# A change to a kernel

A Trainium2 kernel in raw Bass. Each change is traced through the code before it is run; then its result is given, and at the end why.

## The inputs

From the reference program:

~~~python
D_MODEL = 1024
BATCH = 1
SEQ = 1024
DEPTH = 2
DEC_BATCH = 8
DEC_SEQ = 4
PAST_LEN = 2048
PAGE_SIZE = 128
D_MIX = D_MODEL
H_A = 4
W_A = (3 * D_MIX) // 8
DV_A = W_A // H_A
DK_A = DV_A // 2
CHUNK_A = 128
POOL_WINDOWS = (2, 4, 8, 16)
G_B = 4
W_B = D_MIX // 4
CG_B = W_B // G_B
POOL_HIST = 15
DH_C = 64
W_C = D_MIX - W_A - W_B
H_C = W_C // DH_C
Q_BLOCK = 128
D_FF = 4 * D_MODEL
EPS = 1e-6
FGATE_BIAS_C = 3.0
IN_SIZES = (H_A * DK_A, H_A * DK_A, W_A, H_A, H_A, W_A, W_B, W_C, W_C, W_C, H_C)
N_IN = H_A * DK_A * 2 + W_A * 2 + H_A * 2 + W_B + W_C * 3 + H_C
kernel_name = "hymba_mlstm_pool_fox_decode_step"
_drawn_inputs = setup_inputs
def setup_inputs(seed: int = 0) -> dict:
    key = jax.random.key(seed)
    ks = jax.random.split(key, 26)
    f32 = jnp.float32
    def nrm(k, shape, s):
        return jax.random.normal(k, shape, f32) * s
    n_pages = PAST_LEN // PAGE_SIZE
    n_phys = (5 * DEC_BATCH * n_pages + 3) // 4
    page_table = jax.random.permutation(ks[0], n_phys)[:DEC_BATCH * n_pages].reshape(DEC_BATCH, n_pages).astype(jnp.int32)
    off_fa = col_offset(4)
    off_fc = col_offset(10)
    gate_off = jnp.zeros((N_IN,), f32)
    gate_off = gate_off.at[off_fa:off_fa + H_A].set(jnp.linspace(3.0, 6.0, H_A))
    gate_off = gate_off.at[off_fc:off_fc + H_C].set(FGATE_BIAS_C)
    return {
        "x_prompt": nrm(ks[1], (BATCH, SEQ, D_MODEL), 1.0),
        "x_sample": nrm(ks[2], (DEC_BATCH, DEC_SEQ, D_MODEL), 1.0),
        "c_prompt": nrm(ks[3], (BATCH, D_MODEL), 1.0),
        "c_sample": nrm(ks[4], (DEC_BATCH, D_MODEL), 1.0),
        "cache_k": nrm(ks[5], (DEPTH, n_phys, PAGE_SIZE, H_C, DH_C), 1.0),
        "cache_v": nrm(ks[6], (DEPTH, n_phys, PAGE_SIZE, H_C, DH_C), 1.0),
        "cache_logf": jax.nn.log_sigmoid(nrm(ks[7], (DEPTH, n_phys, PAGE_SIZE, H_C), 1.0) + FGATE_BIAS_C),
        "page_table": page_table,
        "state_C": nrm(ks[8], (DEPTH, DEC_BATCH, H_A, DV_A, DK_A), 0.1),
        "state_n": nrm(ks[9], (DEPTH, DEC_BATCH, H_A, DK_A), 0.1),
        "state_m": nrm(ks[10], (DEPTH, DEC_BATCH, H_A), 0.5),
        "state_pool": nrm(ks[11], (DEPTH, DEC_BATCH, POOL_HIST, W_B), 1.0),
        "w_ada": nrm(ks[12], (DEPTH, D_MODEL, 6 * D_MODEL), 0.5 * D_MODEL ** -0.5),
        "b_ada": nrm(ks[13], (DEPTH, 6 * D_MODEL), 0.02),
        "g_norm1": 1.0 + nrm(ks[14], (DEPTH, D_MODEL), 0.05),
        "g_norm2": 1.0 + nrm(ks[15], (DEPTH, D_MODEL), 0.05),
        "w_in": nrm(ks[16], (DEPTH, D_MODEL, N_IN), D_MODEL ** -0.5),
        "b_in": nrm(ks[17], (DEPTH, N_IN), 0.02) + gate_off[None, :],
        "g_head_a": 1.0 + nrm(ks[18], (DEPTH, H_A, DV_A), 0.05),
        "w_pool": nrm(ks[19], (DEPTH, G_B, CG_B, CG_B), CG_B ** -0.5),
        "s_pool": 1.0 + nrm(ks[20], (DEPTH, W_B), 0.1),
        "w_out": nrm(ks[21], (DEPTH, D_MIX, D_MODEL), D_MIX ** -0.5),
        "w_up": nrm(ks[22], (DEPTH, D_MODEL, D_FF), D_MODEL ** -0.5),
        "w_down": nrm(ks[23], (DEPTH, D_FF, D_MODEL), D_FF ** -0.5),
        "g_final": 1.0 + nrm(ks[24], (D_MODEL,), 0.05),
    }
def setup_inputs(seed=0):
    import zlib
    import numpy as np
    out = dict(_drawn_inputs(seed))
    spreads = {}
    factors = {'cache_logf': 4.945, 'g_head_a': 8.0, 's_pool': 3.16}
    for name, (base, spread) in spreads.items():
        noise = np.random.default_rng([zlib.crc32(name.encode()), seed]).standard_normal(out[name].shape)
        drawn = base * np.exp(spread * noise) if base else spread * noise
        out[name] = __import__('jax').numpy.asarray(drawn.astype(out[name].dtype))
    for name, factor in factors.items():
        out[name] = (out[name] * factor).astype(out[name].dtype)
    return out
~~~

## The kernel

This version passes the check below. Parts that the changes do not touch are left out, as marked.

~~~python
import numpy as np
import concourse.bass as bass
from concourse import mybir
from concourse.alu_op_type import AluOpType as ALU
F32, F32R, I32, BF16 = mybir.dt.float32, mybir.dt.float32r, mybir.dt.int32, mybir.dt.bfloat16
ACT = mybir.ActivationFunctionType
AXX = mybir.AxisListType.X
P = 128
LAYERS, DM, DFF = 2, 1024, 4096
SEQ, NB, NT = 1024, 8, 4
NS = NB * NT
TOK = SEQ + NS
NCH, CW = 3, TOK // 3
KT = DM // P
CH = SEQ // P
TT = CH + 1
HA, DK, DV = 4, 48, 96
HC, DH = 6, 64
HIST = 15
PAGES, PG = 16, 128
PAST = PAGES * PG
# ... lines 22 to 24 left out
QA, KA, VA, GT, OA, U, QC, KC, VC, NF = 0, 2, 4, 7, 8, 11, 13, 16, 19, 22
# ... lines 26 to 32 left out
CONST, NCONST = columns([("ident", P), ("tri", P), ("ones", P), ("head", HC * P), ("pair", 2 * P), ("rep", 32),
# ... lines 34 to 38 left out
def trunk(nc, xT, cT, consts, suffix, params, g_final, w_first, first_params, w_ada, next_params, w_in, w_out, w_ff, state, hist, kv, lfT, pages,
# ... lines 40 to 47 left out
    def tile(name, shape, offset, dt=F32):
        made[name] = made.get(name, 0) + 1
        assert made[name] == 1
        return nc.alloc_sbuf_tensor_at(name, shape, dt, offset=offset)
    ROW = TOK * 4
    con = tile("con", [P, NCONST], region(NCONST * 4))
# ... lines 54 to 62 left out
    T0 = region(4 * ROW + 128)
# ... lines 64 to 67 left out
    F = tile("F", [P, NF, TOK], F0)
# ... lines 69 to 84 left out
    PS = nc.alloc_psum_tensor("PS", [P, 8, 512], F32)
# ... lines 86 to 91 left out
    def c(name, rows=P):
        return con[0:rows, CONST[name]]
# ... lines 94 to 105 left out
        def link(ins):
            n[0] += 1
            ins.then_inc(done, 1)
            eng.wait_ge(done, base + n[0])
# ... lines 110 to 160 left out
    def spread_roots(pe, N):
        pe.wait_ge(N["inverted"], 1)
        for half in range(2):
            for g in (half, 2 + half):
                r = slice(32 * g, 32 * g + 32)
                last = nc.tensor.matmul(PS[:, 6 + g // 2, NQ * half:NQ * (half + 1)], con[r, CONST["head"]][:, 0:P], rr[r, 0:NQ],
                                        start=True, stop=True, skip_group_check=True)
            if half == 0:
                last = nc.tensor.matmul(PS[:, 5, 480:512], con[0:32, CONST["head"]][:, 0:P], rr[0:32, NQ:NQ + NS], start=True, stop=True,
                                        skip_group_check=True)
            last.then_inc(N["spread"], 1)
            pe.wait_ge(N["spread"], half + 1)
# ... lines 173 to 176 left out
    def modulate(act, N, sc, sh):
        for k in range(KT):
# ... lines 179 to 182 left out
            nc.scalar.activation(aH[:, k, 0:SEQ], t[:], ACT.Copy).then_inc(N["high"], 1)
    def scale_rows(dve, N, sc, sh):
        link = chain_on(dve, N["chain"])
        def lower_half(k):
            dve.wait_ge(N["high"], k + 1)
            nc.vector.tensor_tensor(aL[:, k, 0:SEQ], plain[k % 4][:], aH[:, k, 0:SEQ].bitcast(F32), ALU.subtract).then_inc(N["low"], 1)
        def sample_columns():
# ... lines 190 to 196 left out
            nc.vector.tensor_tensor(aL[:, :, SEQ:TOK], few[:], aH[:, :, SEQ:TOK].bitcast(F32), ALU.subtract).then_inc(N["few"], 1)
# ... lines 198 to 208 left out
    def stream(name, source, spot=lambda n: n % 2, home=lambda n: (whi[n % 2], wlo[n % 2]), freed=lambda n: NCH * (n - 1) if n >= 2 else 0, landed_before=0):
        loaded = [sem(f"{name}_loaded{i}") for i in range(2)]
        s = {n: sem(f"{name}_{n}") for n in ("high", "split", "done", "room", "used")}
# ... lines 212 to 218 left out
        def split_high(pool, n):
# ... lines 220 to 222 left out
            nc.gpsimd.tensor_copy(home(n)[0][:], raw[spot(n)][:]).then_inc(s["high"], 1)
        def split_low(dve, n):
            wh, wl = home(n)
            dve.wait_ge(s["high"], n + 1)
            nc.vector.tensor_tensor(wl[:], raw[spot(n)][:], wh[:].bitcast(F32), ALU.subtract).then_inc(s["split"], 1)
        return s, load, split_high, split_low
    def part_product(p, part, k, high, low, home=None):
# ... lines 230 to 234 left out
    def panel(pe, s, n, high, low, beside=None, after=None):
# ... lines 236 to 246 left out
    def panel_by_tile(pe, s, n, high, low, tile_ready, beside=None, after=None):
# ... lines 248 to 295 left out
    with nc.Block() as block:
        @block.sync
        def _(sp):
# ... lines 299 to 311 left out
            sp.dma_start(con[:], consts).then_inc(i_con, 16)
# ... lines 313 to 370 left out
        def _(pe):
            def rows(i):
# ... lines 373 to 396 left out
            for i in range(BLOCKS):
                rows(i)
# ... lines 399 to 460 left out
        S = {}
        at = base
        for key, n in (("sums0", 2 * CW), ("sums1", CW), ("square0", 2 * CW), ("square1", 2 * CW), ("roots0", CW // 2), ("roots1", CW // 4)):
# ... lines 464 to 474 left out
    def phase_norm(S, N, first, dest, sc, sh):
# ... lines 476 to 488 left out
        def spread(pe, ph):
            w = WIDE[ph] // 4
            pe.wait_ge(N["inverted"], first + ph + 1)
            for half in range(2):
                for g in (half, 2 + half):
                    r = slice(32 * g, 32 * g + 32)
                    out = PS[:, 3 + g // 2, w * half:w * half + w] if ph == 0 else PS[:, 6 + g // 2, P + w * half:P + w * half + w]
                    last = nc.tensor.matmul(out, con[r, CONST["head"]][:, 0:P], S[f"roots{ph}"][r, :], start=True, stop=True, skip_group_check=True)
                last.then_inc(N["spread"], 1)
                pe.wait_ge(N["spread"], 2 * (first + ph) + half + 1)
# ... lines 499 to 513 left out
        def high(act, ph, k):
            act.wait_ge(N["scaled"], KT * (first + ph) + k + 1)
            nc.scalar.activation(dh[:, k, prompt(ph)], buffer(ph, k)[:, 0:tokens(ph)], ACT.Identity, bias=mod[:, sh + k, 0:1]).then_inc(N["high"], 1)
        def low(dve, ph, k):
            dve.wait_ge(N["high"], KT * (first + ph) + k + 1)
            r = prompt(ph)
            nc.vector.scalar_tensor_tensor(dl[:, k, r], buffer(ph, k)[:, 0:tokens(ph)], mod[:, sh + k, 0:1], dh[:, k, r].bitcast(F32),
                                           ALU.add, ALU.subtract).then_inc(N["low"], 1)
        def samples(dve, link):
# ... lines 523 to 530 left out
            nc.vector.tensor_tensor(dl[:, :, SEQ:TOK], few_[:], dh[:, :, SEQ:TOK].bitcast(F32), ALU.subtract).then_inc(N["few"], 1)
# ... lines 532 to 540 left out
        return sums, spread, root, invert, scale, high, low, finish
    ORDER = PANEL_ROWS
    NPAN = len(ORDER)
    START = 9
    UNITS = [(ch, P) for ch in range(CH)] + [(CH, NS)]
    row_at = lambda r: F0 + r * ROW
    vC = tile("vC", [P, TT, HC * DH], aH0 + 13984)
# ... lines 548 to 553 stand in the diff
    w2, w4, w8 = [tile(f"window{i}", [P, TOK], row_at(18 + i)) for i in range(3)]
    ext = tile("ext", [P, 2, NB, HIST + NT], row_at(21))
    e2 = [tile(f"e{i}", [P, NB, HIST + NT], row_at(21) + 1216 + 640 * i) for i in range(4)]
    tail = tile("tail", [P, 2, HIST], row_at(21) + 1216 + 4 * 640)
    unit0 = row_at(VC)
    qz = tile("qz", [P, 2, 2, P], unit0)
    qs = [tile(f"qs{i}", [P, 2, P], unit0 + 2048 + 1024 * i) for i in range(2)]
    vA = [tile(f"vA{i}", [P, HA, DV + 1], unit0 + 4096 + 1568 * i) for i in range(2)] + [tile("vAs", [P, HA, DV + 1], T0 + 3 * ROW + 2048)]
    num = [tile(f"num{i}", [P, HA, DV + 1], unit0 + 7232 + 1568 * i) for i in range(2)] + [tile("nums", [P, HA, DV + 1], T0 + 2 * ROW + 1792)]
    wK = [tile("wK", [P, 2 * P], unit0 + 10368), tile("wKs", [P, 2 * P], T0 + 2 * ROW + 512)]
# ... lines 564 to 569 left out
    heads = [tile("heads", [P, HA, DV], kept0 + 2208), tile("headss", [P, HA, DV], T0 + 3 * ROW)]
    assert 2208 + 1536 <= 4096
    C0 = tile("C0", [P, 2 * NB, DV + 1], F0)
    wKb = tile("wKb", [P, NB, 2 * P], row_at(KA))
    qB = tile("qB", [P, HA, NB * (NS + NT)], T0 + ROW)
    qss = tile("qss", [P, 2, NS], T0 + 2 * ROW + 1536)
    def projection(l):
# ... lines 577 to 587 left out
        S = {n: sem(f"unit_{n}") for n in names}
# ... lines 589 to 593 left out
        Z = F[:, GT, :]
        ada_loaded = [sem(f"ada_loaded{i}") for i in range(3)]
        ada_rows, ada_taken, ada_folded, ada_moved, ada_clean = (sem(f"ada_{n}") for n in ("rows", "taken", "folded", "moved", "clean"))
# ... lines 597 to 610 left out
        with nc.Block() as block:
            @block.sync
            def _(sp):
# ... lines 614 to 616 left out
                with nc.allow_non_contiguous_dma(reason="rows of 15"):
# ... lines 618 to 648 left out
                sp.dma_start(o_k[bass.ds(l, 1)].rearrange("a p b n -> (a p) b n"), F[:, KC:KC + 3, :]).then_inc(late_store, 16)
# ... lines 650 to 655 left out
                sp.dma_start(o_v[bass.ds(l, 1)].rearrange("a p b n -> (a p) b n"), F[:, VC:VC + 3, :]).then_inc(row_store, 16)
                sp.wait_ge(late_store, 64)
            @block.gpsimd
            def _(pool):
# ... lines 660 to 665 left out
                if begun:
                    pool.sem_inc(s["high"], 2)
# ... lines 668 to 674 left out
                pool.wait_ge(s["high"], 3)
                pool.wait_ge(s["room"], NCH)
                nc.gpsimd.tensor_copy(F[32:32 + HA, GT, :], F[96:96 + HA, QA, :]).then_inc(gated, 1)
                pool.wait_ge(gated, 1)
                nc.gpsimd.tensor_copy(F[0:HA, GT, :], F[32:32 + HA, QA, :]).then_inc(gated, 1)
                pool.wait_ge(gated, 2)
                pool.wait_ge(s["room"], 2 * NCH)
                nc.gpsimd.tensor_copy(F[64:64 + HC, GT, :], F[32:32 + HC, QA + 1, :]).then_inc(gated, 1)
# ... lines 683 to 706 left out
            def _(pe):
# ... lines 708 to 751 left out
                        last = nc.tensor.matmul(PS[0:n, 4, h * P:h * P + n], con[0:HA, CONST["head"]][:, h * P:h * P + n],
                                                Mrow[0:HA, t0:t0 + n], start=True, stop=True)
# ... lines 754 to 862 left out
                nc.tensor.matmul(PS[:, 6, 0:3 * P], ident, con[:, CONST["head"]][:, 0:3 * P], start=True, stop=True).then_inc(ada_clean, 1)
# ... lines 864 to 889 left out
            def _(act):
                def emptied(n, part):
                    r = ORDER[n]
                    act.wait_ge(s["done"], NCH * n + part + 1)
                    nc.scalar.activation(F[:, r, part * CW:(part + 1) * CW], PS[:, part, 0:CW], ACT.Sigmoid if OA <= r < OA + 3 else ACT.Identity,
                                         scale=con[:, CONST["scale"].start + r:CONST["scale"].start + r + 1],
                                         bias=par[:, PARAM["b_in"].start + r:PARAM["b_in"].start + r + 1]).then_inc(s["room"], 1)
                def emptied_first(n):
                    r = ORDER[n]
                    act.wait_ge(s["done"], 5 + n)
                    nc.scalar.activation(three(F[:, r, :]), banks(n), ACT.Identity, scale=con[:, CONST["scale"].start + r:CONST["scale"].start + r + 1],
                                         bias=par[:, PARAM["b_in"].start + r:PARAM["b_in"].start + r + 1]).then_inc(s["room"], NCH)
                def pool_moved(j):
                    act.wait_ge(pooled, j + 1)
                    nc.scalar.activation(three(F[:, U + j, :]), PS[:, 3:6, 0:CW], ACT.Identity, scale=par[:, PARAM["pool"]][:, j:j + 1]).then_inc(mixed_pool, 1)
                def query(u):
# ... lines 906 to 910 left out
                    for e in range(2):
                        r = slice(64 * e, 64 * e + 64)
                        last = nc.scalar.activation(qz[r, :, e, 0:n], F[r, QA:QA + 2, ch * P:ch * P + n], ACT.Copy)
# ... lines 914 to 1009 left out
            def _(dve):
                link = chain_on(dve, chain)
                def log_forget():
                    dve.wait_ge(logs_done, 3)
                    link(nc.vector.tensor_scalar(lf[:], Z, 0.0, None, ALU.min))
                    link(nc.vector.tensor_tensor(lf[:], lf[:], logs[:], ALU.subtract))
# ... lines 1016 to 1024 left out
                    link(nc.vector.tensor_tensor(R3[0:HA, :], F[0:HA, GT, :], Brow[0:HA, :], ALU.subtract))
                def maxima():
                    g = R3[0:HA, :]
                    dve.wait_ge(rows_done, 1)
                    link(nc.vector.tensor_tensor_scan(F[0:HC, GT, 0:SEQ], Mrow[0:HC, 0:SEQ], LC[0:HC, 0:SEQ], 0.0, ALU.mult, ALU.add))
                    link(nc.vector.tensor_tensor_scan(Mrow[0:HA, 0:SEQ], g[:, 0:SEQ], g[:, 0:SEQ], 0.0, ALU.max, ALU.max))
                    m0 = par[0:HA, PARAM["m0"]]
                    for t in range(NT):
# ... lines 1033 to 1038 stand in the diff
                    link(nc.vector.tensor_tensor(w[:, 0:SEQ].rearrange("p (b t) -> p b t", b=CH), pro(R3), end(pro(Mrow), CH, P), ALU.subtract))
                    nc.vector.tensor_tensor(w[:, SEQ:TOK].rearrange("p (b t) -> p b t", b=NB), sam(R3), end(sam(Mrow), NB, NT),
                                            ALU.subtract).then_inc(rows_done, 1)
                    link(nc.vector.tensor_scalar(arow[0:HA, 0:P], Mrow[0:HA, 0:P], -1.0, None, ALU.mult))
                    link(nc.vector.tensor_tensor(pro(arow)[:, 1:CH], pro(Mrow)[:, 0:CH - 1, P - 1:P].to_broadcast([HA, CH - 1, P]),
                                                 pro(Mrow)[:, 1:CH], ALU.subtract))
                    nc.vector.tensor_tensor(sam(arow), per_token(m0), sam(Mrow), ALU.subtract).then_inc(rows_done, 1)
                def window(dst, src, step, rows, n):
                    link(nc.vector.tensor_copy(dst[rows, 0:step], src[rows, 0:step]))
                    link(nc.vector.tensor_tensor(dst[rows, step:n], src[rows, step:n], src[rows, 0:n - step], ALU.add))
                def window_ext(dst, src, step, first, rows):
                    link(nc.vector.tensor_tensor(dst[rows, :, first:], src[rows, :, first:], src[rows, :, first - step:HIST + NT - step], ALU.add))
                def averages(j):
                    if j == 0:
                        dve.wait_ge(s["room"], 4 * NCH)
                        dve.wait_ge(pool_load, 32)
                        for i in range(2):
                            link(nc.vector.tensor_copy(ext[:, i, :, HIST:], F[:, U + i, SEQ:TOK].rearrange("p (b t) -> p b t", b=NB)))
                        nc.vector.tensor_copy(tail[:], F[:, U:U + 2, SEQ - HIST:SEQ]).then_inc(tails, 1)
                    u, ue = F[:, U + j, :], ext[:, j]
# ... lines 1059 to 1073 left out
                    for rows, w, we in parts:
                        wd = con[rows, CONST["width"]][:, j:j + 1]
                        cnt = con[rows, CONST["count"]][:, 16 * j:16 * j + 16]
                        link(nc.vector.tensor_tensor(w[rows, 0:16], w[rows, 0:16], cnt, ALU.mult))
                        link(nc.vector.scalar_tensor_tensor(ubar[j][rows, 0:SEQ], w[rows, 0:SEQ], wd, u[rows, 0:SEQ], ALU.mult, ALU.subtract))
                        link(nc.vector.scalar_tensor_tensor(ubar[j][rows, SEQ:TOK].rearrange("p (b t) -> p b t", b=NB),
                                                            we[rows, :, HIST:], wd, ue[rows, :, HIST:], ALU.mult, ALU.subtract))
                    dve.sem_inc(averaged, 1)
                def clip(u):
# ... lines 1083 to 1087 left out
                    for h in range(HA):
                        last = nc.vector.tensor_scalar(E[u % 2][0:n, h * P:h * P + n], PS[0:n, 4, h * P:h * P + n],
                                                       cols[0:n, ch, 0, h:h + 1], 0.0, ALU.subtract, ALU.max)
                    last.then_inc(S["clipped"], 1)
                def keys(u):
# ... lines 1093 to 1100 left out
                    if u == CH:
# ... lines 1102 to 1104 left out
                        m_ = con[0:n, CONST["batch"]].rearrange("p (b o) -> p b o", o=1).to_broadcast([n, NB, 2 * P])
                        last = nc.vector.tensor_tensor(wKb[0:n], k_, m_, ALU.mult)
                    last.then_inc(S["keys"], 1)
                def scale_query(u):
# ... lines 1109 to 1111 left out
                    if u < CH:
                        nc.vector.tensor_tensor(qs[u % 2][:], F[:, QA:QA + 2, ch * P:ch * P + n], f_, ALU.mult)
                        nc.vector.tensor_copy(alast[:, :, ch:ch + 1], f_[:, :, n - 1:n]).then_inc(S["scaled"], 1)
                        return
                    link(nc.vector.tensor_tensor(qss[:], F[:, QA:QA + 2, SEQ:TOK], f_[:, :, 0:NS], ALU.mult))
# ... lines 1117 to 1125 left out
                def weigh(u):
# ... lines 1127 to 1130 left out
                    if u == CH:
                        m_ = con[0:n, CONST["block"]].rearrange("p (o t) -> p o t", o=1).to_broadcast([n, HA, NS])
# ... lines 1133 to 1179 left out
                def join(u):
                    ch, n = UNITS[u]
                    dve.wait_ge(S["heads"], u + 1)
                    for j in range(3):
                        last = nc.vector.tensor_scalar(F[:, VA + j, ch * P:ch * P + n], PS[:, 3 if u == CH else 4, j * P:j * P + n],
                                                       par[:, PARAM["head"]][:, j:j + 1], None, ALU.mult)
# ... lines 1186 to 1205 left out
                for n in range(START, NPAN):
# ... lines 1207 to 1230 left out
                    if u == CH + 1:
                        dve.wait_ge(S["joined"], CH)
                        for j in range(3):
                            link(nc.vector.tensor_tensor(F[:, OA + j, 0:SEQ], F[:, OA + j, 0:SEQ], F[:, VA + j, 0:SEQ], ALU.mult))
# ... lines 1235 to 1240 left out
                link(nc.vector.tensor_tensor(F[:, OA:OA + 3, SEQ:TOK], F[:, OA:OA + 3, SEQ:TOK], F[:, VA:VA + 3, SEQ:TOK], ALU.mult))
# ... lines 1242 to 1245 left out
    MIX = (OA, OA + 1, OA + 2, U, U + 1, QC, QC + 1, QC + 2)
    PAIRS, QW = HC // 2, PAST // 4 + NT
    GP = 4
    STEPS = PAGES // GP
    VC0 = F0 + VC * ROW
    Fb = tile("Fb", [P, 2, SEQ], VC0)
# ... lines 1252 to 1258 stand in the diff
    KVp = [tile(f"KVp{i}", [P, 2 * HC * DH], a) for i, a in enumerate(kv0)]
    RING = len(kv0) // GP
    D0 = aH0 + 2 * 3072
    LFb = [tile(f"LFb{i}", [P, QW], D0 + 2080 * i) for i in range(3)]
    picked = tile("picked", [P, HC, DH], D0 + 6240)
    lowest = tile("lowest", [P, 4, 2], D0 + 7776)
# ... lines 1265 to 1270 left out
    T1 = T0 + ROW
    Qb = tile("Qb", [P, NB, 3, 32], T1)
    PTs = [tile(f"PTs{i}", [P, GP, P], T1 + 3072 + 2048 * i) for i in range(2)]
    PN = tile("PN", [P, NB, NS], T1 + 7168)
    PTn = [tile(f"PTn{i}", [NS, P], T1 + 8192 + 512 * i) for i in range(2)]
    OsB = tile("OsB", [P, NB, DH], T1 + 9216)
    Sel = tile("Sel", [P, NB, HC * NT], T1 + 11264)
    cum = tile("cum", [HC, NB, NT], T1 + 12032)
    share = tile("share", [NB, P], T1 + 12160)
# ... lines 1280 to 1285 stand in the diff
    chunks = lambda u: units[u][1] // 4 + 1
    LAST = 3 * NB - 1
    assert LAST + 2 == NU + 1
    slots = []
    def page_number(sp, n):
        return sp.value_load(ptab[0:1, n:n + 1], min_val=0, max_val=kv.shape[1] - 1)
    first_numbers = {}
# ... lines 1293 to 1295 left out
    def slot_table():
        def take(key, owner):
            slots.append((key, owner))
        for i in range(NU + 2):
            if i < NU and i % CH == 0:
                for half in range(2):
                    for e in range(2):
                        take(("forget", i // CH, e, half), "act" if e else "dve")
# ... lines 1304 to 1320 left out
            if i >= LAST:
                take((("stats",), ("weights",), ("picked",))[i - LAST], "dve")
    slot_table()
    index = {key: i for i, (key, _) in enumerate(slots)}
    emptied = [sum(o == owner for _, o in slots[:i + 1]) for i, (_, owner) in enumerate(slots)]
    bank = {key: 4 + i % 4 for i, (key, _) in enumerate(slots)}
    piece = {}
    for u in range(NU):
        for e in range(2):
            for a in range(chunks(u)):
                piece[u, e, a] = len(piece)
# ... lines 1332 to 1338 stand in the diff
        lfl = [sem(f"fox_sums{i}") for i in range(3)]
        kvl = [sem(f"fox_kv{i}") for i in range(RING)]
        hp = lambda e: slice(64 * e, 64 * e + 64)
        def is_full(eng, key):
            eng.wait_ge(S["filled"], index[key] + 1)
        def is_empty(eng, key):
# ... lines 1345 to 1349 left out
        with nc.Block() as block:
            @block.sync
            def _(sp):
                def sums_of(b):
                    rows = past_sums[bass.ds(l, 1), :, b].rearrange("a r (o n) -> (a r) o n", o=1).to_broadcast([32, NT, PAST // 4])
                    sp.dma_start(LFb[b % 3][:, 0:QW - NT], rows).then_inc(lfl[b % 3], 16)
# ... lines 1356 to 1362 left out
                for i in range(STEPS, NB * STEPS):
                    b, step = divmod(i, STEPS)
                    if step == 0 and b >= 3:
                        is_full(sp, ("past turned", b - 3))
# ... lines 1367 to 1369 left out
                    if i >= RING:
                        sp.wait_ge(S["past_mixed"], i - RING + 1)
                    for n in pages_of(i):
                        page_in(sp, l, n, numbers[n])
                is_full(sp, ("turned", NU - 2, 1, chunks(NU - 2) - 1))
                for n in range(2):
# ... lines 1376 to 1381 stand in the diff
                nc.gpsimd.memset(LFn[:], BIG).then_inc(S["zero"], 1)
                nc.gpsimd.memset(PN[:], 0.0).then_inc(S["zero"], 1)
                nc.gpsimd.tensor_copy(cum[:], LC[0:HC, SEQ:TOK].rearrange("p (b t) -> p b t", b=NB)).then_inc(S["cumulated"], 1)
                pool.wait_ge(S["zero"], 3)
                for j in range(3):
                    for e in range(2):
                        r = hp(e)
                        h = 2 * j + e
                        nc.gpsimd.tensor_copy(Qb[r, :, j, h * NT:(h + 1) * NT], F[r, QC + j, SEQ:TOK].rearrange("p (b t) -> p b t", b=NB))\
# ... lines 1391 to 1398 left out
                for i in range(NU):
                    b, part = divmod(i, 3)
                    if i == 0:
                        is_empty(pool, ("new",))
                        fill(0)
                    if part == 0:
                        pool.wait_ge(S["past_exp"], b + 1)
# ... lines 1406 to 1411 stand in the diff
                    nc.gpsimd.tensor_copy(whi[n][:], raw[n][:]).then_inc(out_high, 1)
# ... lines 1413 to 1424 stand in the diff
                        pe.wait_ge(S["low"], 2 * i)
                    n = (qb + 1) * P
                    for half in range(qb // 4 + 1):
                        m = min(512, n - 512 * half)
                        for e in range(2):
                            nc.tensor.matmul(PS[:, 2 * e + half, 0:m], F[hp(e), QC + j, qb * P:(qb + 1) * P],
                                             F[hp(e), KC + j, 512 * half:512 * half + m], start=True, stop=half < qb // 4)
                    if i == 0:
                        pe.wait_ge(S["masks"], 2)
                    for e in range(2):
                        nc.tensor.matmul(PS[:, 2 * e + qb // 4, m - P:m], one_hot[:], future[:], start=False, stop=True).then_inc(S["qk"], 1)
                def turn(u):
                    for e in range(2):
                        pe.wait_ge(S["exp"], 2 * u + e + 1)
                        for a in range(chunks(u)):
                            key = ("turned", u, e, a)
                            has_room(pe, key)
                            for k in range(4 * a, min(4 * a + 4, units[u][1] + 1)):
                                last = nc.tensor.transpose(PS[:, bank[key], (k % 4) * P:(k % 4 + 1) * P], Trow[u % 2][e][:, k * P:(k + 1) * P], ident)
                            last.then_inc(S["filled"], 1)
                def mixed(u):
# ... lines 1446 to 1448 left out
                    if u + 1 < NU:
                        turn_inverse(u + 1, bank[key])
                    if (u + 2) % 3 == 1 and (u + 2) // 3 < NB:
                        new_turned((u + 2) // 3, bank[key])
                    for k in range(qb + 1):
                        for e in range(2):
                            if k % 4 == 0:
                                is_empty(pe, ("turned", u, e, k // 4))
                            last = nc.tensor.matmul(PS[hp(e), bank[key], 0:P], vC[:, k, (2 * j + e) * DH:(2 * j + e + 1) * DH],
                                                    PT[piece[u, e, k // 4] % 6][:, k % 4, :], start=k == 0, stop=k == qb, skip_group_check=True)
                    last.then_inc(S["filled"], 1)
                def new():
# ... lines 1461 to 1464 left out
                    nc.tensor.matmul(PS[96:128, bank[key], 0:NS], con[0:HC, CONST["rep"]], cum[:].rearrange("p b t -> p (b t)"),
                                     start=True, stop=False, skip_group_check=True)
                    for b in range(NB):
                        for j in range(3):
                            last = nc.tensor.matmul(PS[96:128, bank[key], NT * b:NT * b + NT], Qb[:, b, j, :],
                                                    F[:, KC + j, SEQ + NT * b:SEQ + NT * b + NT], start=False, stop=j == 2, skip_group_check=True)
                    last.then_inc(S["filled"], 1)
                def scores(b):
                    key = ("scores", b)
                    has_room(pe, key)
                    for step in range(STEPS):
                        i = b * STEPS + step
                        pe.wait_ge(kvl[i % RING], 16 * GP * (i // RING + 1))
                        for j in range(3):
                            for q in range(GP):
                                last = nc.tensor.matmul(PS[32 * q:32 * q + 32, bank[key], step * PG:(step + 1) * PG], Qb[:, b, j, :],
                                                        KVp[GP * (i % RING) + q][:, j * PG:(j + 1) * PG],
                                                        start=j == 0, stop=j == 2, skip_group_check=True)
                    last.then_inc(S["filled"], 1)
                def past_turned(b):
# ... lines 1485 to 1487 left out
                    for step in range(STEPS):
                        last = nc.tensor.transpose(PS[:, bank[key], step * P:(step + 1) * P], LFb[b % 3][:, step * PG:(step + 1) * PG], ident)
                    last.then_inc(S["filled"], 1)
                    if b == 0:
                        key = ("new turned", b)
                        has_room(pe, key)
                        turn_inverse(0, bank[key])
                        new_turned(b, bank[key]).then_inc(S["filled"], 1)
# ... lines 1496 to 1503 left out
                def past_mixed(b):
# ... lines 1505 to 1507 left out
                    for step in range(STEPS):
                        i = b * STEPS + step
                        for q in range(GP):
                            last = nc.tensor.matmul(PS[32 * q:32 * q + 32, bank[key], 0:HC * DH], PTs[b % 2][:, step, 32 * q:32 * q + 32],
                                                    KVp[GP * (i % RING) + q][:, HC * DH:2 * HC * DH], start=step == 0,
                                                    stop=step == STEPS - 1 and q < GP - 1, skip_group_check=True)
                        last.then_inc(S["past_mixed"], 1)
                    pe.wait_ge(S["new_out"], b + 1)
                    nc.tensor.matmul(PS[96:128, bank[key], 0:HC * DH], PTn[b % 2][:, 96:128], vC[0:NS, CH, :], start=False, stop=True,
                                     skip_group_check=True).then_inc(S["filled"], 1)
                def turn_stats():
# ... lines 1519 to 1521 left out
                    nc.tensor.transpose(PS[0:NB, bank[key], 0:P], low[:, 0:NB], ident)
                    nc.tensor.transpose(PS[0:NB, bank[key], P:2 * P], low[:, NB:2 * NB], ident).then_inc(S["filled"], 1)
                def turn_weights():
                    key = ("weights",)
                    has_room(pe, key)
                    pe.wait_ge(S["weights"], 1)
                    nc.tensor.transpose(PS[:, bank[key], 0:NB], share[:], ident[0:NB, 0:NB]).then_inc(S["filled"], 1)
                def pick():
                    key = ("picked",)
                    has_room(pe, key)
                    pe.wait_ge(S["selected"], NB + 1)
                    for b in range(NB):
                        for e in range(2):
                            sel = Sel[:, b, :].rearrange("p (j e t) -> p e j t", j=3, e=2)[:, e]
                            last = nc.tensor.matmul(PS[hp(e), bank[key], 12 * b:12 * b + 12], OsB[:, b, :], sel,
                                                    start=True, stop=True, skip_group_check=True)
                    last.then_inc(S["filled"], 1)
                for i in range(NU + 2):
                    if i < NU:
                        if i % CH == 0:
                            forget(i // CH)
                        query_key(i)
                    b, part = divmod(i, 3)
                    if b < NB and part == 2:
                        past_mixed(b)
# ... lines 1547 to 1562 left out
            def turned_copy(eng, copy, name, u):
                for e in range(2):
                    for a in range(chunks(u)):
                        key = ("turned", u, e, a)
                        if slots[index[key]][1] == name:
                            is_full(eng, key)
                            at_ = piece[u, e, a]
                            if at_ >= 6:
                                is_full(eng, ("mixed", piece_user[at_ - 6]))
                            m = min(4, units[u][1] + 1 - 4 * a)
                            copy(PT[at_ % 6][:, 0:m, :], PS[:, bank[key], 0:m * P].rearrange("p (k n) -> p k n", k=m)).then_inc(S[name], 1)
            @block.vector
            def _(dve):
                link = chain_on(dve, S["chain"])
                def forget(j):
                    for half in range(2):
# ... lines 1579 to 1584 left out
                        nc.vector.tensor_copy(Fb[:, 0, half * 512:(half + 1) * 512], PS[:, bank[key], :]).then_inc(S["dve"], 1)
# ... lines 1586 to 1624 left out
                def mixed(u):
# ... lines 1626 to 1633 left out
                    nc.vector.tensor_tensor(F[:, QC + j, qb * P:(qb + 1) * P], PS[:, bank[key], 0:P], norms[u % 2][:], ALU.mult).then_inc(S["dve"], 1)
                def past_mixed(b):
                    key = ("past mixed", b)
                    is_full(dve, key)
                    if b:
                        dve.wait_ge(S["selected"], b)
# ... lines 1640 to 1643 left out
                    nc.vector.tensor_reduce(OsB[:, b, :], picked[:].rearrange("p h d -> p d h"), axis=AXX, op=ALU.add).then_inc(S["selected"], 1)
                def gather_stats():
                    key = ("stats",)
                    is_full(dve, key)
                    nc.vector.tensor_copy(both[:], PS[0:NB, bank[key], 0:2 * P].rearrange("p (a n) -> p a n", a=2)).then_inc(S["dve"], 1)
                    is_empty(dve, key)
                    link(nc.vector.tensor_reduce(top[:], both[:, 0, :].rearrange("p (q r) -> p r q", q=4), axis=AXX, op=ALU.min))
                    nc.vector.tensor_tensor(four(share[:]), wide_top, four(both[:, 0, :]), ALU.subtract).then_inc(S["gap"], 1)
                    dve.wait_ge(S["share"], 1)
# ... lines 1653 to 1655 left out
                    nc.vector.tensor_tensor(four(share[:]), four(share[:]), wide_top, ALU.mult).then_inc(S["weights"], 1)
                def pick_weights():
# ... lines 1658 to 1661 left out
                    nc.vector.tensor_tensor(Sel[:], k_, w_, ALU.mult).then_inc(S["selected"], 1)
                    dve.wait_ge(S["selected"], NB + 1)
# ... lines 1664 to 1671 left out
                for i in range(NU + 2):
# ... lines 1673 to 1681 left out
                    if i == 1:
                        is_full(dve, ("new turned", 0))
                        new_turned(0, bank["new turned", 0])
                        take_inverse(0, bank["new turned", 0]).then_inc(S["dve"], 1)
# ... lines 1686 to 1698 left out
                    if i == LAST + 2:
                        is_full(dve, ("mixed", max(u for at_, u in enumerate(piece_user) if at_ % 6 < 2)))
                        dve.wait_ge(out_high, 1)
                        nc.vector.tensor_tensor(wlo[0][:], raw[0][:], whi[0][:].bitcast(F32), ALU.subtract).then_inc(out_split, 1)
                        picked_out()
            @block.scalar
            def _(act):
                copy = lambda out, in_: nc.scalar.activation(out, in_, ACT.Copy)
                def forget(j):
                    for half in range(2):
# ... lines 1709 to 1714 left out
                        copy(Fb[:, 1, half * 512:(half + 1) * 512], PS[:, bank[key], :]).then_inc(S["act"], 1)
# ... lines 1716 to 1725 left out
                def past_turned(b):
# ... lines 1727 to 1730 left out
                    copy(PTs[b % 2][:], PS[:, bank[key], :].rearrange("p (k n) -> p k n", k=GP)).then_inc(S["act"], 1)
                for i in range(NU + 2):
# ... lines 1733 to 1745 left out
                    if i == LAST:
                        act.wait_ge(S["gap"], 1)
                        nc.scalar.activation(share[:], share[:], ACT.Exp).then_inc(S["share"], 1)
    def out_and_mlp(l):
# ... lines 1750 to 1781 left out
        reload, high, late_high, mixed, chain, residual, stored = (sem(f"out_{n}") for n in
# ... lines 1783 to 1788 left out
        ada_rows, ada_taken, ada_folded, ada_moved, ada_clean, nxt_loaded = (sem(f"ada_{n}") for n in ("rows", "taken", "folded", "moved", "clean", "next"))
# ... lines 1790 to 1795 left out
        with nc.Block() as block:
# ... lines 1797 to 1823 left out
            def _(pool):
                def mix_high(part, k):
                    nc.gpsimd.tensor_copy(hH[:, k, cut(part)], F[:, MIX[k], cut(part)]).then_inc(late_high, 1)
# ... lines 1827 to 1926 left out
            def _(act):
# ... lines 1928 to 1969 left out
                for k in range(KT):
                    nc.scalar.activation(hH[:, k, cut(0)], F[:, MIX[k], cut(0)], ACT.Copy).then_inc(high, 1)
# ... lines 1972 to 1991 left out
            def _(dve):
# ... lines 1993 to 2005 left out
                def mix_low(part, k):
                    if part:
                        dve.wait_ge(late_high, KT * (part - 1) + k + 1)
                    else:
                        dve.wait_ge(high, k + 1)
                    nc.vector.tensor_tensor(hL[:, k, cut(part)], F[:, MIX[k], cut(part)], hH[:, k, cut(part)].bitcast(F32), ALU.subtract).then_inc(mixed, 1)
# ... lines 2012 to 2044 left out
                def by_phases(run):
                    _, _, _, invert, scale, _, low, _ = (mid, end)[run]
                    final = run and last_layer
                    rows = final_rows(0)
                    for ph in range(2):
                        for j in range(KT):
# ... lines 2051 to 2056 left out
                            for k in beside:
                                next(rows) if final else scale(dve, 0, k)
# ... lines 2059 to 2081 left out
                for g in range(FF_GROUPS):
                    for j in range(KT):
# ... lines 2084 to 2091 left out
                        nc.vector.tensor_tensor(aL[:, j, :], t, aH[:, j, :].bitcast(F32), ALU.subtract).then_inc(s["used"], 1)
# ... lines 2093 to 2124 left out
def input_columns():
# ... lines 2126 to 2132 left out
    for t, o, n in ((OA, 5, 384), (VA, 2, 384), (U, 6, 256), (QC, 7, 384), (KC, 8, 384), (VC, 9, 384)):
# ... lines 2134 to 2136 left out
    return idx
def constants():
    c = np.zeros((P, NCONST), np.float32)
    p, n = np.arange(P)[:, None], np.arange(P)[None]
    c[:, CONST["ident"]] = p == n
    c[:, CONST["tri"]] = np.where(n > p, BIG, 0)
    c[:, CONST["ones"]] = 1.0 / DM
# ... lines 2144 to 2149 stand in the diff
        c[h, at:at + 64] = 1
    t = np.arange(NS)[None]
    c[:, CONST["block"]] = p // NT == t // NT
    c[:, CONST["later"]] = np.where(np.arange(NT)[None] > p % NT, BIG, 0)
    c[:, CONST["batch"]] = p // NT == np.arange(NB)[None]
    for j in range(2):
        w = np.where(p < 64, (2, 8)[j], (4, 16)[j])
        t = np.arange(16)[None]
        c[:, CONST["count"].start + 16 * j:CONST["count"].start + 16 * j + 16] = w / np.minimum(w, t + 1)
        c[:, CONST["width"].start + j] = 1 / w[:, 0]
    s = np.ones(NF)
    s[KA:KA + 2] = DK ** -0.5
    s[QC:QC + 3] = -DH ** -0.5
    c[:, CONST["scale"]] = s
    c[:, CONST["eps"]] = EPS
    c[:, CONST["fold"]] = p % 32 == np.arange(9)[None]
    c[:, CONST["own"]] = (p % 32) // NT == np.arange(HC)[None]
    c[:, CONST["pick"]] = p % 32 == np.arange(HC * NT)[None]
# ... lines 2168 to 2171 left out
def kernel(**a):
# ... lines 2173 to 2176 left out
    rows = np.concatenate([a["x_prompt"].reshape(SEQ, DM), a["x_sample"].reshape(NS, DM)])
# ... lines 2178 to 2184 left out
    for name, v in (("b_in", b_in), ("b_ada", a["b_ada"]), ("g2", a["g_norm2"]),
                    ("head", a["g_head_a"].reshape(L, -1)), ("pool", a["s_pool"])):
# ... lines 2187 to 2207 left out
    ins = {
        "xT": feature_major(rows), "cT": feature_major(np.concatenate([a["c_prompt"], a["c_sample"]])),
# ... lines 2210 to 2251 left out
~~~

## The check

Each version is built for the chip and then run in the instruction-level simulator with its race detector on. The run must end, and the outputs must be finite and agree with the reference within bounds. A version can fail by a data race, a semaphore race, a deadlock, NaN or inf, wrong values, a read of memory that it has not written, or a refusal by the build. The simulator fills memory that was never written with NaN and refuses most reads of bytes that still belong to an earlier tile.

## Change 1, to the kernel above

~~~diff
--- before.py
+++ after.py
@@ -548,6 +548,8 @@
     small0 = aH0 + 13984 + TT * HC * DH * 4
     R3, Brow, mtrow, logs, lf = [tile(name, [P, TOK], row_at(r)) for r, name in enumerate(("R3", "Brow", "mtrow", "logs", "lf"), QC)]
     LC, Mrow, arow = [tile(name, [P, TOK], T0 + r * ROW) for r, name in enumerate(("LC", "Mrow", "arow"))]
+    forget_parts = tile("forget_parts", [P, TOK], row_at(GT), F32R)
+    forget_high = tile("forget_high", [P, TOK], row_at(QC + 4), F32R)
     E = [tile(f"E{s}", [P, 4 * P], T0 + 3 * ROW + 2048 * s) for s in range(2)]
     mid_rows = tile("mid_rows", [P, 3 * P], T0 + 3 * ROW)
     ubar = [tile(f"ubar{j}", [P, TOK], row_at(16 + j)) for j in range(2)]
@@ -1033,6 +1035,11 @@
                         before = m0 if t == 0 else sam(Mrow)[:, :, t - 1]
                         link(nc.vector.tensor_tensor(sam(Mrow)[:, :, t], before, sam(R3)[:, :, t], ALU.max))
                     link(nc.vector.tensor_tensor(mtrow[0:HA, :], Brow[0:HA, :], Mrow[0:HA, :], ALU.add))
+                    whole, high = F[0:HC, GT, 0:SEQ], forget_high[0:HC, 0:SEQ]
+                    link(nc.vector.tensor_copy(high, whole))
+                    link(nc.vector.tensor_tensor(forget_parts[32:32 + HC, 0:SEQ], whole, high.bitcast(F32), ALU.subtract))
+                    link(nc.vector.memset(forget_parts[0:32, 0:SEQ].bitcast(F32), 0.0))
+                    link(nc.vector.tensor_copy(forget_parts[0:HC, 0:SEQ], high.bitcast(F32)))
                     def end(view, n, width):
                         return view[:, :, width - 1:width].to_broadcast([HA, n, width])
                     w = R3[32:32 + HA, :]
@@ -1252,7 +1259,6 @@
     Trow = [[tile(f"Trow{s}{e}", [P, SEQ], W0 + 4096 * (2 * s + e)) for e in range(2)] for s in range(2)]
     PT = [tile(f"PT{i}", [P, 4, P], a) for i, a in enumerate([W0 + 16384 + 2048 * i for i in range(4)] + [VC0 + 8192, VC0 + 10240])]
     assert 8192 + 4096 <= 3 * ROW
-    Frow = F[0:HC, GT, 0:SEQ]
     early = (15, 16, 17, 18, 20)
     kv0 = [small0 + 3072 * i for i in early + tuple(i for i in range(22) if i not in early)] + [aH0 + 3072 * i for i in range(2)]
     assert small0 + 22 * 3072 + 1600 <= F0 + GT * ROW
@@ -1280,6 +1286,7 @@
     LFn = tile("LFn", [P, NB, NT], T0 + 4 * ROW)
     one_hot = tile("one_hot", [P, P], T0, BF16)
     future = tile("future", [P, P], T0 + 256, BF16)
+    row_spread = tile("row_spread", [32 + HC, 2 * P], T0 + 512, F32R)
     norms = [tile(f"norms{i}", [P, P], T0 + 2112 + 512 * i) for i in range(2)]
     units = [(j, qb) for j in range(PAIRS) for qb in (0, 7, 2, 5, 1, 6, 3, 4)]
     NU = len(units)
@@ -1332,7 +1339,7 @@
     piece_user = [u for u, e, a in piece]
     def attention(l):
         names = ("filled", "act", "dve", "qk", "low", "exp", "inverted", "new_out", "chain", "zero", "query", "cumulated", "fill", "min", "past_exp", "pad",
-                 "past_mixed", "gap", "share", "weights", "selected", "masks")
+                 "past_mixed", "gap", "share", "weights", "selected", "masks", "rows")
         S = {n: sem(f"fox_{n}") for n in names}
         values_out = sem("in_rows_out")
         out_loaded, out_high, out_split = [sem(f"ff_loaded{n}") for n in range(2)], sem("ff_high"), sem("ff_split")
@@ -1376,6 +1383,12 @@
                     sp.dma_start(raw[n][:], w_out[l * KT + n]).then_inc(out_loaded[n], 16)
             @block.gpsimd
             def _(pool):
+                def spread_rows(j):
+                    if j:
+                        for e in range(2):
+                            is_full(pool, ("forget", j - 1, e, 1))
+                    nc.gpsimd.tensor_copy(row_spread[:], c("head", 32 + HC)[:, 2 * j * P:(2 * j + 2) * P]).then_inc(S["rows"], 1)
+                spread_rows(0)
                 nc.gpsimd.tensor_copy(one_hot[:], ident).then_inc(S["masks"], 1)
                 nc.gpsimd.tensor_copy(future[:], c("tri")).then_inc(S["masks"], 1)
                 nc.gpsimd.memset(Qb[:], 0.0).then_inc(S["zero"], 1)
@@ -1406,6 +1419,8 @@
                         nc.gpsimd.tensor_copy(PN[:, b, NT * b:NT * b + NT], LFb[b % 3][:, QW - NT:QW]).then_inc(S["pad"], 1)
                     if part == 1 and b + 1 < NB:
                         fill(b + 1)
+                    if i in (2, CH + 2):
+                        spread_rows(i // CH + 1)
                 for n in range(2):
                     pool.wait_ge(out_loaded[n], 16)
                     is_full(pool, ("turned", NU - 1, n, chunks(NU - 1) - 1))
@@ -1413,12 +1428,13 @@
             @block.tensor
             def _(pe):
                 def forget(j):
+                    pe.wait_ge(S["rows"], j + 1)
                     for half in range(2):
                         for e in range(2):
                             key = ("forget", j, e, half)
                             has_room(pe, key)
-                            nc.tensor.matmul(PS[:, bank[key], :], con[0:HC, CONST["head"]][:, (2 * j + e) * P:(2 * j + e + 1) * P],
-                                             F[0:HC, GT, half * 512:(half + 1) * 512], start=True, stop=True).then_inc(S["filled"], 1)
+                            nc.tensor.matmul(PS[:, bank[key], :], row_spread[:, e * P:(e + 1) * P], forget_parts[0:32 + HC, half * 512:(half + 1) * 512],
+                                             start=True, stop=True).then_inc(S["filled"], 1)
                 def query_key(i):
                     j, qb = units[i]
                     if i:
@@ -2144,6 +2160,7 @@
     c[::32, CONST["head"].start:CONST["head"].start + P] = 1
     for h in range(HC):
         c[h, CONST["head"].start + h * P:CONST["head"].start + (h + 1) * P] = 1
+        c[32 + h, CONST["head"].start + h * P:CONST["head"].start + (h + 1) * P] = 1
         c[h, CONST["rep"].start + h * NT:CONST["rep"].start + (h + 1) * NT] = 1
     for h in range(HA):
         at = CONST["pair"].start + (h // 2) * P + 64 * (h % 2)
~~~

### Trace

1. The hunks in order.
- a. Two float32r tiles: `forget_parts` over F row `GT` (7), `forget_high` over row `QC + 4` (17), the bytes of `lf`.
- b. In `maxima` on VectorE: four linked instructions on those tiles, reading `F[0:HC, GT, 0:SEQ]`.
- c. The name `Frow` is removed.
- d. Tile `row_spread`, [38, 256] float32r, at `T0 + 512`.
- e. Semaphore `rows`.
- f. GpSimd `spread_rows(0)` at the head of the attention block.
- g. `spread_rows(1)` and `spread_rows(2)` at i = 2 and i = 10.
- h. `forget(j)` on TensorE waits on `rows` and multiplies `row_spread` by `forget_parts[0:38]`.
- i. Constant `head`: rows 32 to 37 get ones in block h.

2. Hunk b, the operands of the subtract. The line is `tensor_tensor(forget_parts[32:32 + HC, 0:SEQ], whole, high.bitcast(F32), ALU.subtract)`. Both SBUF inputs start at partition 0 and the output starts at 32. The Trainium skill, "VectorE: DVE Perf Modes", says the compiler refuses a `tensor_tensor` whose SBUF inputs start on different partitions, and ties the hang to inputs in different quadrants. These inputs start together, so neither case arises. The start partitions used are 0 and 32, both quadrant boundaries. Each of the four instructions goes through `link`, which waits for completion. The memset therefore zeroes partitions 0 to 5 only after the subtract has read `whole`, and the last copy refills them from `high`.

3. Hunk b, who else uses those bytes? `lf` is written and read in `log_forget`, earlier on VectorE through `link`. `maxima` also waits `dve.wait_ge(rows_done, 1)`. Other readers of `lf`, and the panel that later fills F row 17 (`KC + 1`), are in left-out lines. Row `GT`: ScalarE's reads of `Z` precede `dve.wait_ge(logs_done, 3)`, and VectorE's `F[0:HA, GT, :]` read is linked. Partitions 64 to 69 of `GT` are untouched, since the new writes cover 0 to 37. In attention, `forget_parts[0:38, 0:1024]` is read under its own name: 0 to 31 come from the memset and copy, 32 to 37 from the subtract. All read bytes are written.

4. Hunk b, the memset's dtype. The memset writes through `.bitcast(F32)`, and partitions 6 to 31 keep that write when the float32r matmul reads them. The other producers write the float32r view directly. Does the build accept a float32r matmul operand produced as plain fp32? The Trainium skill does not say. The question stays open as a risk.

5. Hunk d, bytes. `ROW` = 1056 × 4 = 4224. `row_spread` takes 256 × 4 = 1024 bytes, `T0` + 512 to 1536. `future` ends at 512 and `norms0` starts at 2112, so no attention tile overlaps. It does lie over `LC` (`T0` + 0 to 4224), columns 128 to 383. In attention GpSimd reads only `LC[0:HC, SEQ:TOK]`, bytes 4096 to 4224, outside the new tile. The prompt columns of `LC` were consumed by the scan in the projection block. For the sample columns this suspicion closes on the byte ranges.

6. Hunks e to h, counts. `PAIRS` = 3, `NU` = 24. `forget` runs at i = 0, 8, 16 and waits `rows` ≥ 1, 2, 3. GpSimd increments before its loop, at i = 2 (`2 // 8 + 1` = 1) and at i = 10 (`10 // 8 + 1` = 2): three increments by one engine. Overwrite of `row_spread`: `spread_rows(1)` waits `is_full` on `("forget", 0, e, 1)`, slots 2 and 3, so `filled` ≥ 3 and ≥ 4, which is the completion of all four matmuls of j = 0. For j = 2 the same wait covers the four of j = 1. Increment 2 therefore follows TensorE's wait for 1, and increment 3 follows its wait for 2, so each wait has one satisfying increment. How `sem` resets a name for the second layer is left out.

7. A cycle? `spread_rows(0)` waits on nothing new. GpSimd at i = 2 needs `forget(0)`, done at TensorE's i = 0, and has passed only `past_exp` ≥ 1 at i = 0. TensorE needs it at i = 8. GpSimd at i = 10 has passed `past_exp` ≥ 4 (i = 9, b = 3) and needs `forget(1)` from TensorE's i = 8. TensorE needs it at i = 16, after `past_mixed(3)` at i = 11, which comes after batch 3's exponentials. GpSimd's steps run ahead of TensorE's waits in each case.

8. Hunk h, shapes and values. The stationary operand is [38, 128] and the moving one [38, 512], both from partition 0, into one bank with `start=True`. Block h = 2j + e of `head` must select rows h and 32 + h. For h ≥ 1, rows h and 32 + h are one and the rest zero. For h = 0, `c[::32, head block 0] = 1` gives rows 0 and 32, as hunk i would. Rows 6 to 31 are zero on both sides and finite. The sum is high + low = `whole`, up to float32r rounding of the small remainder.

9. Hunk i, other readers of `head`. The constant is shared, so each printed reader is checked.
- `spread_roots` and `spread` use `con[r, CONST["head"]][:, 0:P]`, block 0 on 32-row groups. Hunk i writes block 0 only at row 32, already one. Rows 33 to 37 change only in blocks 1 to 5. Unaffected.
- Line 751 uses `con[0:HA, ...]`, rows 0 to 3, which are unchanged.
- `nc.tensor.matmul(PS[:, 6, 0:3 * P], ident, con[:, CONST["head"]][:, 0:3 * P], start=True, stop=True).then_inc(ada_clean, 1)` copies blocks 0 to 2 on all partitions into bank 6. Partition 33, columns 128 to 255, and partition 34, columns 256 to 383, now hold 1 instead of 0. Does anything consume those values? The content was already a non-zero pattern (ones on rows 0, 32, 64, 96, 1, 2), and the semaphore is named `ada_clean`, which fits a rewrite of the bank with finite data rather than a value in use. The readers are left out, so the printed lines show no wrong value from it.

10. Hunk c. No printed line uses `Frow`. The old `forget` spelled out `F[0:HC, GT, ...]`, and that read is replaced.

11. Hunk f, neighbours on GpSimd. The copy reads `con` in SBUF on partitions 0 to 37 and writes the same partitions. The next instructions write `one_hot` and `future`, different bytes, and read only `con`. No cross-core read of fresh data arises.

12. Weighing. No printed line gives a certain fault. The open risks, in the order met, are a build refusal of the fp32 memset under a float32r operand (step 4), an unseen access to row 17 or `GT` against the new VectorE writes (step 3), and the changed bank 6 content (step 9). The riskiest new access that the printed lines decide is the overwrite of `row_spread`, closed by `is_full(pool, ("forget", j - 1, e, 1))` and `pe.wait_ge(S["rows"], j + 1)`. The version is expected to pass.

Verdict before the run: it passes the check (chance of passing: 62 in 100).

### Result

The version passed the check. It also gave the right result on a Trainium2 chip.

## Why change 1 passed

A near version read memory that it had not written, or went out of bounds:

~~~text
RuntimeError: Attempt to read data for sbuf tensor forget_parts_509 (id: 117) accessed memory that's potentially conflicting with
  - F_59 (line 51, 
~~~

From that version to this one:

~~~diff
--- before.py
+++ after.py
@@ -1039,4 +1039,5 @@
                     link(nc.vector.tensor_copy(high, whole))
                     link(nc.vector.tensor_tensor(forget_parts[32:32 + HC, 0:SEQ], whole, high.bitcast(F32), ALU.subtract))
+                    link(nc.vector.memset(forget_parts[0:32, 0:SEQ].bitcast(F32), 0.0))
                     link(nc.vector.tensor_copy(forget_parts[0:HC, 0:SEQ], high.bitcast(F32)))
                     def end(view, n, width):
~~~

The matmul in `forget` reads `forget_parts[0:32 + HC, half * 512:(half + 1) * 512]`, partitions 0 to 37. The tile lies over row `GT` of `F`. The subtract writes `forget_parts[32:32 + HC, 0:SEQ]`, 6 partitions, and the last copy writes `forget_parts[0:HC, 0:SEQ]`, 6 more. The 26 partitions 6 to 31 are written under the new name only by `nc.vector.memset(forget_parts[0:32, 0:SEQ].bitcast(F32), 0.0)`.

The near version lacks that line. Those 26 partitions then still belong to `F`, which fits the message: a read of `forget_parts_509` conflicting with `F_59`. The printed part of the message names no instruction; the matmul is the only printed read of the tile, so it is likely the one refused. The deciding rule is the simulator's, seen in the message: in most reads, this matmul's among them, every byte read through a tile must last have been written through that tile, even where the matching rows of `row_spread` are zero.

The memset's position also matters. It covers the partitions of `whole`, so it follows the linked subtract and precedes the copy from `high`. On a chip, zero rows would cancel finite leftovers but not NaN or inf; no chip run of the near version is shown.

The trace in hindsight. Step 3 decided it: it listed the writers of the 38 partitions read, "0 to 31 come from the memset and copy, 32 to 37 from the subtract". No step's conclusion is false, but three details are. Step 7 says that GpSimd at i = 2 has passed only `past_exp` ≥ 1, while the printed loop also waits at `is_empty(pool, ("new",))` when i is 0. Step 9 calls the `con[0:HA, ...]` matmul line 751, while the marker above it ends at 751, so it is line 752. Step 12 says "in the order met" and lists step 4 before step 3. The result settles three doubts for these inputs: the build accepts the fp32 memset under a float32r operand (step 4), the race detector found no clash on row 17 or `GT` (step 3), and the changed bank 6 content spoils no output (step 9). Steps 3, 6 and 9 rested on left-out lines, step 9 on a guess from the name `ada_clean`, and step 7 on TensorE's only partly printed schedule. Steps 4 and 12 listed the memset as a risk and did not name it as the protecting line.

To carry over. When a new tile is laid over an older tile's bytes and a matmul reads a partition range filled in separate pieces, list which instruction writes each partition under the new name. The gap partitions need a write too, even where the other operand's rows are zero.
